# A change to a kernel

A Trainium2 kernel in raw Bass. Each change is traced through the code before it is run; then its result is given, and at the end why.

## The inputs

From the reference program:

~~~python
D_MODEL = 1024
BATCH = 1
SEQ = 1024
DEPTH = 1
D_MIX = D_MODEL
D_A = D_MIX // 2
D_B = D_MIX - D_A
CHUNK = 128
H_A = 4
HD_A = D_A // H_A
H_B = 4
HD_B = D_B // H_B
CONV_W = 31
D_FF = 4 * D_MODEL
IN_COLS = 2 * D_A + 2 * D_B
EPS = 1e-6
DEPTH_2 = 2
N_A_LAYERS = DEPTH_2 // 2
N_B_LAYERS = DEPTH_2 - N_A_LAYERS
QB = 128
DA_HEAD_DIM = 64
DA_HEADS = D_MODEL // (2 * DA_HEAD_DIM)
DA_QK = DA_HEADS * 2 * DA_HEAD_DIM
DA_V = DA_HEADS * 2 * DA_HEAD_DIM
DA_IN = 2 * DA_QK + DA_V + DA_V
LAMBDA_INIT = tuple(0.8 - 0.6 * math.exp(-0.3 * l) for l in range(N_A_LAYERS))
SB_HEAD_DIM = 64
SB_HEADS = D_MODEL // SB_HEAD_DIM
SB_W = SB_HEADS * SB_HEAD_DIM
SB_IN = SB_W + SB_W
ROPE_THETA = 500000.0
ROT_DIM = DA_HEAD_DIM // 4
RMS_EPS = 1e-6
_drawn_inputs = setup_inputs
def setup_inputs(seed=0):
    out = dict(first_inputs(seed))
    for name, value in second_inputs(seed + 1).items():
        if name != "x":
            out[name + "_2"] = value
    return out
def setup_inputs(seed=0):
    import zlib
    import numpy as np
    out = dict(_drawn_inputs(seed))
    spreads = {}
    factors = {'sgu_ln_g': 3.856,
     'sgu_ln_b': 8.0,
     'conv_ln_b': 4.939,
     'a_norm_2': 4.021,
     'a_q_norm_2': 8.0,
     'a_k_norm_2': 8.0,
     'a_lq1_2': 7.542,
     'a_lk1_2': 5.4,
     'a_lk2_2': 4.772,
     'a_subln_2': 6.245,
     'kv_norm_2': 7.005,
     'b_norm_2': 7.102}
    for name, (base, spread) in spreads.items():
        noise = np.random.default_rng([zlib.crc32(name.encode()), seed]).standard_normal(out[name].shape)
        drawn = base * np.exp(spread * noise) if base else spread * noise
        out[name] = __import__('jax').numpy.asarray(drawn.astype(out[name].dtype))
    for name, factor in factors.items():
        out[name] = (out[name] * factor).astype(out[name].dtype)
    return out
~~~

## The kernel

This version passes the check below. Parts that the changes do not touch are left out, as marked.

~~~python
import math
from contextlib import ExitStack
import concourse.bass as bass
from concourse import mybir
F32 = mybir.dt.float32
F16 = mybir.dt.float16
BF16 = mybir.dt.bfloat16
I32 = mybir.dt.int32
ALU = mybir.AluOpType
ACT = mybir.ActivationFunctionType
AX = mybir.AxisListType
P = 128
S = 1024
D = 1024
KT = D // P
NT = S // P
EPS = 1e-6
TAPS = 31
PAD = TAPS - 1
LAM0 = 0.8 - 0.6
NEG = -1.0e30
TINY = 1.0e-30
EXPONENT = 0x7F800000
ROWS = {"norm1_g": 0, "norm2_g": 8, "final_g": 16, "a_norm_2": 24, "kv_norm_2": 32, "b_norm_2": 40,
        "conv_b": 48, "conv_ln_g": 52, "conv_ln_b": 56}
LINE = {"sgu_ln_g": (0, 512), "sgu_ln_b": (512, 512), "a_q_norm_2": (1024, 64), "a_k_norm_2": (1088, 64),
        "a_lq1_2": (1152, 64), "a_lk1_2": (1216, 64), "a_lq2_2": (1280, 64), "a_lk2_2": (1344, 64),
        "a_subln_2": (1408, 128), "sgu_b": (1536, 512)}
class Engine:
    def __init__(self, sem):
        self.sem, self.n, self.ops, self.seen = sem, 0, [], {}
    def wait(self, *marks):
        for m in marks:
            if m is None:
                continue
            sem, value = m
            if self.seen.get(sem.name, 0) < value:
                self.seen[sem.name] = value
                self.ops.append(lambda e, s=sem, v=value: e.wait_ge(s, v))
    def do(self, fn, *after):
        self.wait(*after)
        self.n += 1
        self.ops.append(lambda e: fn(e).then_inc(self.sem, 1))
        return self.sem, self.n
    def go(self, fn, *after):
        self.wait(*after)
        self.ops.append(fn)
    def load(self, ring, fn, *after):
        self.wait(*after)
        ring.count += 16
        self.ops.append(lambda e: fn(e).then_inc(ring.sem, 16))
        return ring.sem, ring.count
class Place:
    def __init__(self, ap, sem=None):
        self.ap, self.sem, self.count, self.free = ap, sem, 0, ()
def block_kernel(nc, A):
    ctx = ExitStack()
    with ctx:
        def sb(name, shape, dt=F32):
            return ctx.enter_context(nc.sbuf_tensor(name, shape, dt))
        def sem(name):
            return ctx.enter_context(nc.semaphore(name))
        PE, AC, DV, PO, SP = (Engine(sem(n)) for n in ("s_pe", "s_act", "s_dve", "s_pool", "s_sp"))
        R0 = sb("R0", [P, 8192])
        R1 = sb("R1", [P, 8192])
        R2 = sb("R2", [P, 8192])
        R3 = sb("R3", [P, 4096 + 4 * (S + PAD)])
        RG = sb("RG", [P, 16384])
# ... lines 69 to 71 left out
        WS = RG[:, 8192:16384]
        ident = sb("ident", [P, P])
        ones = sb("ones", [P, P])
        OV = sb("OV", [P, 2304])
# ... lines 76 to 88 left out
        PB = sb("PB", [P, 256])
# ... lines 90 to 97 left out
        scl = sb("scl", [P, 96])
# ... lines 99 to 101 left out
        PS = ctx.enter_context(nc.psum_tensor("PS", [P, 4096], F32))
        banks = [Place(PS[:, 512 * i:512 * i + 512]) for i in range(8)]
        turn = [0]
        def next_bank(among=range(8)):
            b = banks[among[turn[0] % len(among)]]
            turn[0] += 1
            return b
        xs = nc.dram_tensor("xspill", [P, 8192], F32, kind="Internal").ap()
        xs2 = nc.dram_tensor("xspill2", [P, 8192], F32, kind="Internal").ap()
        columns = [0]
        def column(n=1):
            if columns[0] % 24 + n > 24:
                columns[0] += 24 - columns[0] % 24
            c = 72 + columns[0] % 24
            columns[0] += n
            return scl[:, c:c + n]
        def kept(i):
            return scl[:, 48 + i:49 + i]
        def across(col, m):
            out = column()
            return out, PO.do(lambda e: e.partition_all_reduce(out, col, P, bass.bass_isa.ReduceOp.max), m)
        def factor(inv, top, m, bits=14):
            f = column()
            m = DV.do(lambda e: e.tensor_scalar(inv, top, TINY, 2.0 ** -bits, ALU.max, ALU.mult), m)
            m = DV.do(lambda e: e.tensor_scalar(inv.bitcast(I32), inv.bitcast(I32), EXPONENT, None, ALU.bitwise_and), m)
            return inv, f, DV.do(lambda e: e.reciprocal(f, inv), m)
        def halves(src, high, low, f, m, *after):
            mh = AC.do(lambda e: e.activation(high, src, ACT.Copy, scale=f), m, *after)
            return DV.do(lambda e: e.scalar_tensor_tensor(out=low, in0=src, scalar=f, in1=high, op0=ALU.mult,
                                                          op1=ALU.subtract), mh)
# ... lines 132 to 139 left out
        class Weight:
# ... lines 141 to 156 left out
            def load(self):
                r = self.raw
                self.loaded = SP.load(r, lambda e: e.dma_start(r.ap.rearrange("p (k n) -> p k n", k=self.k), self.src),
                                      *r.free)
            def peak(self):
                col = column()
                m = DV.do(lambda e: e.tensor_reduce(col, self.raw.ap, AX.X, ALU.max, apply_absolute_value=True),
                          self.loaded)
                self.top = across(col, m)
            def convert(self):
                self.inv, f, m = factor(kept(self.i % 3), *self.top)
                flat_h = self.slot.ap.bitcast(F16)
                self.mark = halves(self.raw.ap, flat_h[:, 0:4096], flat_h[:, 4096:8192], f, m, *self.slot.free)
                self.raw.free = (self.mark,)
            def scale(self, key, inv, m=None):
                if key not in self.combined:
                    c = kept(3 + 2 * (self.i % 3) + len(self.combined))
                    m = DV.do(lambda e: e.tensor_tensor(c, self.inv, inv, ALU.mult), m, self.mark)
                    self.combined[key] = (c, m)
                return self.combined[key]
        W = [Weight(i) for i in range(len(order))]
        state = {"loaded": 0, "measured": 0, "converted": 0, "tick": 0}
        def load_next():
            if state["loaded"] < len(W):
                W[state["loaded"]].load()
                state["loaded"] += 1
        def measure_next():
            W[state["measured"]].peak()
            state["measured"] += 1
        def convert_next():
            W[state["converted"]].convert()
            state["converted"] += 1
            if state["loaded"] == 2 or state["converted"] >= state["loaded"]:
                load_next()
        def need(i):
            while state["converted"] <= i:
                if state["measured"] == state["converted"]:
                    measure_next()
                convert_next()
            return W[i]
# ... lines 197 to 228 left out
        def flat(name):
            a = A[name]
            while len(a.shape) > 1 and a.shape[0] == 1:
                a = a[0]
            return a
# ... lines 234 to 250 left out
        for dst, src in smalls:
# ... lines 252 to 254 left out
        G = R3[:, 4096:4096 + 4 * (S + PAD)].rearrange("p (m t) -> p m t", m=4)
        m_pad = DV.do(lambda e: e.memset(G[:, :, 0:PAD], 0.0))
        def evac(eng, fn, bank, mark, *more):
            m = eng.do(fn, mark, *more)
            bank.free = (m,)
            return m
        def view_kt(R):
            return R[:, 0:8192].rearrange("p (k n) -> p k n", k=8)
        def view_tk(R):
            return R[:, 0:8192].rearrange("p (t k n) -> p t k n", t=8, k=8)
        XT = view_kt(R1)
# ... lines 266 to 282 left out
        PE.go(lambda e, b=b: e.transpose(b.ap[:, 0:60], rows_t, ident[0:60, 0:60]), m_id, sm, *b.free)
        m = PE.do(lambda e, b=b: e.transpose(b.ap[:, 128:252], taps_t, ident[0:124, 0:124]))
        DV.do(lambda e, b=b: e.tensor_copy(cols[:, :], b.ap[:, 0:60]), m)
        m_cols = evac(DV, lambda e, b=b: e.tensor_copy(taps, b.ap[:, 128:252]), b, m)
        LB0 = R0[:, 3712:4224]
        HINV = scl[:, 0:6]
# ... lines 289 to 298 left out
        for c, dst in enumerate((lng, lnb, LB0)):
# ... lines 300 to 322 left out
        def stats(n, X, sq, ready, banks_of=range(8), rcol=0):
# ... lines 324 to 328 left out
            b = next_bank(banks_of)
            PE.wait(m2, *b.free)
            for t in range(4):
                for k in range(2):
# ... lines 333 to 342 left out
        dg_free = [()]
        def spread(n, m_rs, banks_of=range(8), rcol=0, src=None):
            r = src if src is not None else (lambda t: rs[:, rcol + 4 * n + t:rcol + 4 * n + t + 1])
            for t in range(4):
                m = DV.do(lambda e, t=t: e.tensor_scalar(dg[:, t, :], ident[:, :], r(t), None, ALU.mult),
                          m_rs, *dg_free[0])
            b = next_bank(banks_of)
            PE.wait(m, *b.free)
            m = PE.do(lambda e: e.matmul(b.ap[:, :], ones[:, :], dg[:, :, :].rearrange("p t q -> p (t q)"),
                                         start=True, stop=True))
            dg_free[0] = (m,)
            return b, m
        def gain(name, k):
            c = ROWS[name] + k
            return cols[:, c:c + 1]
        def apply(n, X, out, g, b, m, *after):
            for k in range(8):
                m = DV.do(lambda e, k=k: e.scalar_tensor_tensor(
                    out=out(k), in0=X[:, k, 512 * n:512 * n + 512].rearrange("p (t q) -> p t q", t=4),
                    scalar=gain(g, k), in1=b.ap[:, :].rearrange("p (t q) -> p t q", t=4),
                    op0=ALU.mult, op1=ALU.mult), m, *after)
            b.free = (m,)
            return m
        def apply_h(n, X, g, b, m, tmp, *after):
            free, got = {}, [None, None]
            def low(k, mt):
                t, key = tmp(k)
                v = lambda a: a.rearrange("p (t q) -> p t q", t=4)
                mh = AC.do(lambda e: e.copy(HT[:, 4 * n:4 * n + 4, 0, k, :], v(t)), mt, *after)
                eng = (DV, PO)[k % 2]
                ml = eng.do(lambda e: e.tensor_tensor(HT[:, 4 * n:4 * n + 4, 1, k, :], v(t), HT[:, 4 * n:4 * n + 4, 0, k, :],
                                                      ALU.subtract), mh)
                free[key] = ml
                got[k % 2] = ml
            wait = []
            for k in range(8):
                t, key = tmp(k)
                mt = DV.do(lambda e, k=k, t=t: e.scalar_tensor_tensor(
                    out=t, in0=X[:, k, 512 * n:512 * n + 512], scalar=gain(g, k), in1=b.ap[:, :],
                    op0=ALU.mult, op1=ALU.mult), m, free.get(key))
                wait.append((k, mt))
                if len(wait) > 2:
                    low(*wait.pop(0))
            b.free = (mt,)
            for w in wait:
                low(*w)
            return DV.do(lambda e: e.tensor_copy(mx[:, 0:1], epst[:, 0:1]), got[0], got[1], m_eps)
        def norm_job(n, X, sq, ready, g, out, after=(), rcol=0):
            got = []
            def first():
                got.append(stats(n, X, sq, ready(), rcol=rcol))
            def second():
                b, m = spread(n, got[0], rcol=rcol)
                if out is None:
                    got[0] = apply_h(n, X, g, b, m, lambda k: (sq[:, k, :], k), *after)
                else:
                    got[0] = apply(n, X, out, g, b, m, *after)
            return got, first, second
        def run(products, inserts):
            for i, f in enumerate(products):
                for g in inserts.get(i, ()):
                    g()
                f()
        HT = R0[:, :].bitcast(F16).rearrange("p (t s k q) -> p t s k q", t=8, s=2, k=8)
        NORM = {"norm1_g": 0, "norm2_g": 1, "a_norm_2": 3, "kv_norm_2": 4, "b_norm_2": 5}
        def h_rhs(k, n, s):
            return HT[:, 4 * n:4 * n + 4, s, k, :]
        def product_t(w, m, n, rhs, ready, among=range(8)):
            b = next_bank(among)
            PE.wait(w.mark, ready, *b.free)
            for k in range(w.k):
                for wp, hs in ((w.high, 0), (w.high, 1), (w.low, 0)):
                    first, last = k == 0 and hs == 0 and wp is w.high, k == w.k - 1 and wp is w.low
                    f = lambda e, k=k, wp=wp, hs=hs, first=first, last=last: e.matmul(
                        b.ap[:, :], wp[:, k, 128 * m:128 * m + 128], rhs(k, n, hs), start=first, stop=last)
                    if last:
                        mark = PE.do(f)
                    else:
                        PE.go(f)
            w.slot.free = (mark,)
            tick(w)
            return b, mark
        def product_n(w, t, lhs, ready, among=range(8)):
            b = next_bank(among)
            PE.wait(w.mark, ready, *b.free)
            for k in range(8):
                for hs, wp in ((0, w.high), (0, w.low), (1, w.high)):
                    first, last = k == 0 and hs == 0 and wp is w.high, k == 7 and hs == 1
                    f = lambda e, k=k, wp=wp, hs=hs, first=first, last=last: e.matmul(
                        b.ap[:, :], lhs(k, t, hs), wp[:, k, :], start=first, stop=last)
                    if last:
                        mark = PE.do(f)
                    else:
                        PE.go(f)
            w.slot.free = (mark,)
            tick(w)
            return b, mark
        def h_lhs(k, t, s):
            return HT[:, t, s, k, :]
        def h_scale(w, norm):
            i = NORM[norm]
            return w.scale(norm, HINV[:, i:i + 1], m_hinv)
        w_val, w_gate, w_v, w_u = W[:4]
        SQ = R3[:, 0:4096].rearrange("p (k n) -> p k n", k=8)
# ... lines 447 to 454 left out
        MIX = view_kt(R2)
        V = R3[:, 0:4096].rearrange("p (t d) -> p t d", t=8)
# ... lines 457 to 461 left out
        def value(m, n):
            vals[(m, n)] = product_t(w_val, m, n, h_rhs, m_h[n])
# ... lines 464 to 476 left out
        def tap(w, m):
            return taps[:, 4 * w + m:4 * w + m + 1]
        def conv_first(m):
            m_conv[m] = (PO if m == 0 else DV).do(lambda e: e.tensor_scalar(MIX[:, 4 + m, :], G[:, m, 0:S], tap(0, m),
                                                        gain("conv_b", m), ALU.mult, ALU.add),
                              m_g[m][0], m_g[m][1], m_pad, m_x0)
        def conv_tap(m, w):
            m_conv[m] = DV.do(lambda e: e.scalar_tensor_tensor(
                out=MIX[:, 4 + m, :], in0=G[:, m, w:w + S], scalar=tap(w, m), in1=MIX[:, 4 + m, :],
                op0=ALU.mult, op1=ALU.add), m_conv[m])
        todo, todo2, SHARE = [], [], 17
        tap_free = [None, None]
        def conv_tap2(m, w):
            j = w % 2
            p = R2[:, 2048 + 1024 * j:3072 + 1024 * j]
            mp = AC.do(lambda e: e.activation(p, G[:, m, w:w + S], ACT.Copy, scale=tap(w, m)), m_g[m][0], m_g[m][1],
                       m_pad, m_x0, tap_free[j])
            m_conv[m] = PO.do(lambda e: e.tensor_tensor(MIX[:, 4 + m, :], MIX[:, 4 + m, :], p, ALU.add), mp, m_conv[m])
            tap_free[j] = m_conv[m]
        def run_taps2(k):
            for _ in range(min(k, len(todo2))):
                todo2.pop(0)()
        def run_taps(k):
            for _ in range(min(k, len(todo))):
                todo.pop(0)()
# ... lines 502 to 539 left out
        for mi in range(4):
# ... lines 541 to 559 left out
        for h in range(4):
            for n in range(2):
                b = next_bank()
                PE.wait(m_sguK, m_bsK, *b.free)
                PE.go(lambda e, b=b, h=h: e.matmul(
                    b.ap[:, :].rearrange("p (c t) -> p c t", c=4), ones[0:1, :],
# ... lines 566 to 577 left out
        for mi in range(4):
# ... lines 579 to 588 left out
        for n in range(2):
            b = next_bank()
            PE.wait(*b.free)
            for mi in range(4):
                for t in range(4):
# ... lines 594 to 601 left out
        MH = R3[:, 0:8192].bitcast(F16).rearrange("p (s k n) -> p s k n", s=2, k=8)
# ... lines 603 to 624 left out
        def residual(b, m, X, k, n, c, *more):
            return evac(DV, lambda e: e.scalar_tensor_tensor(
                out=X[:, k, 512 * n:512 * n + 512], in0=b.ap[:, :], scalar=c, in1=X[:, k, 512 * n:512 * n + 512],
                op0=ALU.mult, op1=ALU.add), b, m, *more)
        def mix_rhs(k, n, s):
            return MH[:, s, k, 512 * n:512 * n + 512]
        SQ = R2[:, 0:4096].rearrange("p (k n) -> p k n", k=8)
        SQn = R2[:, 4096:8192].rearrange("p (k n) -> p k n", k=8)
        m_r = [None, None]
        def out_product(w, k0, mi, n, rhs, ready, X, rec, inv, key):
            def go():
                b, m = product_t(w, mi, n, rhs, ready())
                c, mc = w.scale(key, inv())
                rec[n] = residual(b, m, X, k0 + mi, n, c, mc)
            return go
# ... lines 640 to 651 left out
        FT = R2[:, 0:4096].rearrange("p (k n) -> p k n", k=4)
        FH = [R3[:, 4096 * i:4096 * i + 4096].bitcast(F16).rearrange("p (s k n) -> p s k n", s=2, k=4)
# ... lines 654 to 682 left out
        pend_f = []
        def f_evac(b, m, mi, n, cc, mc, z, cols8):
            v = FT[:, mi, 512 * n:512 * n + 512]
            m = evac(AC, lambda e: e.activation(v, b.ap[:, :], ACT.Relu, scale=cc), b, m, mc, *ft_free[0])
            return DV.do(lambda e: e.tensor_tensor_reduce(v, v, v, 1.0, 0.0, ALU.mult, ALU.max, cols8[:, z:z + 1]), m)
        def split_f(c):
            f_inv[c], f, m = factor(kept(11 + c % 2), *f_top[c])
            got = []
            for n in range(2):
                cs = slice(512 * n, 512 * n + 512)
                got.append(halves(FT[:, :, cs], FH[c % 2][:, 0, :, cs], FH[c % 2][:, 1, :, cs], f, m, *fh_free[c % 2]))
            m_fh[c] = got
            ft_free[0] = (got[1],)
        def down(c, n):
            w = need(2 * c + 8 if c < 7 else 21)
            rhs = lambda k, n, s: FH[c % 2][:, s, k, 512 * n:512 * n + 512]
            fs = [out_product(w, 0, mi, n, rhs, lambda: m_fh[c][n], XT, m_out, lambda: f_inv[c], "f") for mi in range(8)]
            if n == 1:
                fs.append(lambda: fh_free.__setitem__(c % 2, ((PE.sem, PE.n),)))
            return fs
        def x_out(n):
            return lambda k: XT[:, k, 512 * n:512 * n + 512].rearrange("p (t q) -> p t q", t=4)
        def final_jobs(n):
            r = m_out[n]
            old = (PE.sem, PE.n)
            SQa, SQb = (R2[:, 4096:8192], R2[:, 0:4096]) if n == 0 else (R3[:, 0:4096], R3[:, 4096:8192])
            SQa, SQb = (a.rearrange("p (k n) -> p k n", k=8) for a in (SQa, SQb))
            ja, fa, ga = norm_job(n, XT, SQa, lambda: (r, old), "final_g", x_out(n))
            jb, fb, gb = norm_job(n, XT, SQb, lambda: (ja[0], old, *ft_free[0]), "a_norm_2", None, (old,), rcol=8)
            return ja, fa, ga, jb, fb, gb
# ... lines 713 to 727 left out
        QT = view_tk(R2)
        KTt = view_kt(R3)
        VV = R1[:, :].rearrange("p (t d) -> p t d", t=8)
# ... lines 731 to 760 left out
            def turn_it():
                bt = next_bank()
                for h in range(4):
                    m = PE.do(lambda e, h=h: e.transpose(bt.ap[:, 128 * h:128 * h + 128], q[:, 128 * h:128 * h + 128],
                                                         ident[:, :]), mp, *bt.free)
                qkb_free[u % 2] = (m,)
                src = bt.ap[:, :].rearrange("p (h q) -> p h q", h=4)
                dst = QT[:, t, 4 * c:4 * c + 4, :] if which == 0 else KTt[:, 4 * c:4 * c + 4, 128 * t:128 * t + 128]
                return evac(AC, lambda e: e.copy(dst, src), bt, m, m_sqdone if which else m_ffn)
# ... lines 770 to 810 left out
        GG = R0[:, :].rearrange("p (t d) -> p t d", t=8)
# ... lines 812 to 826 left out
        EA = [WS[:, 1024 * i:1024 * i + 1024] for i in range(4)]
        E2 = [WS[:, 4096 + 1024 * i:5120 + 1024 * i] for i in range(2)]
        AT = [WS[:, 6144 + 1024 * i:7168 + 1024 * i].rearrange("p (j q) -> p j q", j=8) for i in range(2)]
        s_free = [banks[0].free + banks[1].free, banks[2].free + banks[3].free]
        units = [(i, h) for i in range(NT) for h in range(8)]
        ea_free = [(), (), (), ()]
        e2_free = [(), ()]
        at_free = [(), ()]
        m_a = {}
        m_at = {}
        at_done = {}
        def score(u):
# ... lines 839 to 841 left out
            for c in range(2):
                z = PS[:, 1024 * c:1024 * c + 1024]
                pr = slice(64 * c, 64 * c + 64)
                PE.wait(m_qk, m_proj, *s_free[c])
                for q in range(0, w, 512):
                    n = min(512, w - q)
# ... lines 848 to 854 left out
                E = EA[u % 4] if c == 0 else E2[u % 2]
# ... lines 856 to 886 left out
        def pv(u):
            i, h = units[u]
            bo = banks[6 + h // 4]
            PE.wait(*m_at[u], m_vv, *bo.free)
            for j in range(i + 1):
                m = PE.do(lambda e, j=j: e.matmul(bo.ap[:, 128 * (h % 4):128 * (h % 4) + 128], AT[u % 2][:, j, :],
# ... lines 893 to 909 left out
        def finish(bt4):
# ... lines 911 to 915 left out
            for t in range(4):
                i = 4 * bt4 + t
                eng = PO if bt4 == 0 or t % 2 else DV
                OO = R2[:, 1024 * i:1024 * i + 1024]
# ... lines 920 to 945 left out
        N = len(units)
# ... lines 947 to 962 left out
        m_work = (PE.sem, PE.n)
        m_work2 = m_ss[7]
        for s_ in slots[1:]:
# ... lines 966 to 970 left out
        SQ = R2[:, 0:4096].rearrange("p (k n) -> p k n", k=8)
        for n in range(2):
            fs = []
            for c in range(2):
                for mi in range(4):
                    def go(n=n, c=c, mi=mi):
                        b, m = product_t(W[30 + c], mi, n, h_rhs, m_ot[n])
                        cc, mc = W[30 + c].scale(n, o_inv[n])
                        m_x3[n] = residual(b, m, X3, 4 * c + mi, n, cc, mc, m_xb)
                    fs.append(go)
            if n == 0:
                run(fs, {4: [lambda: finish_turn(1, mks1, range(8))]})
                m_n0 = (PE.sem, PE.n)
            else:
                r0 = m_x3[0]
                j0, f0, g0 = norm_job(0, X3, SQ, lambda: (r0, m_n0), "kv_norm_2", None, (m_n0,))
                run(fs, {2: [f0], 4: [g0]})
        m_on = (PE.sem, PE.n)
        j1, f1, g1 = norm_job(1, X3, SQ, lambda: (m_x3[1], m_on), "kv_norm_2", None, (m_on,))
        m_h = [j0[0], None]
        spill2 = Place(None, sem("s_spill2"))
        K2 = view_kt(R1)
        V2 = R2[:, :].rearrange("p (t d) -> p t d", t=8)
        for c in range(2):
            order = [(mi, n) for n in range(2) for mi in range(4)] if c == 0 else \
                    [(mi, n) for mi in range(4) for n in range(2)]
            for z, (mi, n) in enumerate(order):
                if c == 0 and z == 1:
                    f1()
                if c == 0 and z == 3:
                    g1()
                    m_h[1] = j1[0]
                w = need(32 + c)
                b, m = product_t(w, mi, n, h_rhs, m_h[n])
                cc, mc = h_scale(w, "kv_norm_2")
                m_k2 = evac(AC, lambda e, b=b, c=c, mi=mi, n=n, cc=cc: e.activation(
                    K2[:, 4 * c + mi, 512 * n:512 * n + 512], b.ap[:, :], ACT.Copy, scale=cc), b, m, mc, m_work)
        m_spill2 = AC.load(spill2, lambda e: e.dma_start(xs2, R3[:, 0:8192]), m_x3[0], m_x3[1])
        m_hv = [None, None]
        ov_tmp = lambda k: (OV[:, 512 * (k % 4):512 * (k % 4) + 512], k % 4)
        m_h2 = []
        for t in range(NT):
            for c in range(2):
                w = need(34 + c)
                b, m = product_n(w, t, h_lhs, m_h[t // 4])
                cc, mc = h_scale(w, "kv_norm_2")
                m_v2 = evac(AC, lambda e, b=b, c=c, t=t, cc=cc: e.activation(
                    V2[:, t, 512 * c:512 * c + 512], b.ap[:, :], ACT.Copy, scale=cc), b, m, mc, m_work)
            if t == 4:
                m_hv[0] = m_t3
                b, m = spread(0, m_h[1])
                m_h2.append(apply_h(0, X3, "b_norm_2", b, m, ov_tmp, m_hv[0]))
            m_t3 = (PE.sem, PE.n)
        m_hv[1] = (PE.sem, PE.n)
        Q2 = view_kt(R3)
        for c in range(2):
            order = [(mi, n) for n in range(2) for mi in range(4)] if c == 0 else \
                    [(mi, n) for mi in range(4) for n in range(2)]
            for z, (mi, n) in enumerate(order):
                if c == 0 and z == 0:
                    b, m = spread(1, m_h[1])
                    m_h2.append(apply_h(1, X3, "b_norm_2", b, m, ov_tmp, m_hv[1]))
                w = need(36 + c)
                b, m = product_t(w, mi, n, h_rhs, m_h2[n])
                cc, mc = h_scale(w, "b_norm_2")
                m_q2 = evac(AC, lambda e, b=b, c=c, mi=mi, n=n, cc=cc: e.activation(
                    Q2[:, 4 * c + mi, 512 * n:512 * n + 512], b.ap[:, :], ACT.Copy, scale=cc), b, m, mc, m_spill2,
                    *m_h2)
        need(39)
        state["hold"] = True
        m_gg2 = []
        for t in range(NT):
            two = [product_n(W[38 + c], t, h_lhs, m_h2[t // 4]) for c in range(2)]
            for c in range(2):
                b, m = two[c]
                cc, mc = h_scale(W[38 + c], "b_norm_2")
                m = evac(AC, lambda e, b=b, c=c, t=t, cc=cc: e.activation(
                    GG[:, t, 512 * c:512 * c + 512], b.ap[:, :], ACT.Silu, scale=cc), b, m, mc, two[1][1])
            m_gg2.append(m)
        m_pr2 = (PE.sem, PE.n)
        need(40)
        over3 = AC.load(over, lambda e: e.dma_start(OV[:, 2048:2176], A["c_ms"]), m_h2[1])
        m_ms = DV.do(lambda e: e.tensor_copy(msb[:, :], OV[:, 2048:2176]), over3, m_pr2)
        EB = [WS[:, 1024 * i:1024 * i + 1024] for i in range(4)]
        EC = [WS[:, 4096 + 1032 * i:4096 + 1032 * i + 1025] for i in range(2)]
        ATs = [OV[:, 0:1024], OV[:, 1024:2048]]
        AT2 = [a.rearrange("p (j q) -> p j q", j=8) for a in ATs]
        m_one = None
        for i in range(2):
            m_one = DV.do(lambda e, i=i: e.memset(EC[i][:, 1024:1025], 1.0), m_pr2)
        units = [(i, h) for i in range(NT) for h in range(16)]
        s_free = [banks[0].free + banks[1].free, banks[2].free + banks[3].free]
        eb_free = [()] * 4
        ec_free = [()] * 2
        at_free = [()] * 2
        m_a, m_at = {}, {}
        def sb_score(u):
            i, h = units[u]
            w = 128 * (i + 1)
            c, lo = u % 2, 1024 - w
            pr = slice(64 * (h % 2), 64 * (h % 2) + 64)
            z = PS[:, 1024 * c:1024 * c + 1024]
            PE.wait(m_k2, m_q2, m_pr2, m_ms, *s_free[c])
            for q in range(0, w, 512):
                n = min(512, w - q)
                PE.go(lambda e, q=q, n=n: e.matmul(z[:, q:q + n], Q2[pr, h // 2, 128 * i:128 * i + 128],
                                                   K2[pr, h // 2, q:q + n], start=True, stop=True))
            m = PE.do(lambda e: e.matmul(z[:, w - 128:w], identb[:, :], msb[:, :], start=False, stop=True,
                                         skip_group_check=True))
            eb, ec = EB[u % 4], EC[u % 2]
            mc = AC.do(lambda e: e.activation(ec[:, lo:1024], z[:, 0:w], ACT.Sigmoid, scale=-0.125), m, *ec_free[u % 2])
            mb = AC.do(lambda e: e.activation(eb[:, 0:w], z[:, 0:w], ACT.Sigmoid, scale=0.125), m, *eb_free[u % 4])
            s_free[c] = (mb,)
            back = lambda a: a[:, lo + 1:1025][:, ::-1]
            md = DV.do(lambda e: e.tensor_tensor_scan(back(ec), back(ec), back(ec), 1.0, ALU.mult, ALU.bypass),
                       mc, m_one)
            m_a[u] = DV.do(lambda e: e.tensor_tensor(eb[:, 0:w], eb[:, 0:w], ec[:, lo + 1:1025], ALU.mult), md, mb)
            ec_free[u % 2] = (m_a[u],)
        def sb_turn(u):
            i, h = units[u]
            mk = []
            for g in range(0, i + 1, 4):
                bt = banks[4 + (g // 4 if i > 3 else u % 2)]
                cnt = min(4, i + 1 - g)
                for j in range(g, g + cnt):
                    m = PE.do(lambda e, j=j, bt=bt: e.transpose(bt.ap[:, 128 * (j % 4):128 * (j % 4) + 128],
                                                               EB[u % 4][:, 128 * j:128 * j + 128], ident[:, :]),
                              m_a[u], *bt.free)
                src = bt.ap[:, 0:128 * cnt].rearrange("p (j q) -> p j q", j=cnt)
                dst = AT2[u % 2][:, g:g + cnt, :]
                if g or (i < 4 and u % 2):
                    mk.append(evac(DV, lambda e, src=src, dst=dst: e.tensor_copy(dst, src), bt, m, *at_free[u % 2]))
                else:
                    mk.append(evac(AC, lambda e, src=src, dst=dst: e.copy(dst, src), bt, m, *at_free[u % 2]))
            eb_free[u % 4] = (m,)
            m_at[u] = mk
        m_gate = {}
        def sb_pv(u):
            i, h = units[u]
            bo = banks[6 + h // 8]
            PE.wait(*m_at[u], m_v2, *bo.free)
            for j in range(i + 1):
                m = PE.do(lambda e, j=j: e.matmul(bo.ap[:, 64 * (h % 8):64 * (h % 8) + 64], AT2[u % 2][:, j, :],
                                                  V2[:, j, 64 * h:64 * h + 64], start=(j == 0), stop=(j == i)))
            at_free[u % 2] = (m,)
            if h % 8 == 7:
                g = h // 8
                m_gate[(i, g)] = evac(DV, lambda e: e.tensor_tensor(
                    GG[:, i, 512 * g:512 * g + 512], bo.ap[:, :], GG[:, i, 512 * g:512 * g + 512], ALU.mult),
                    bo, m, m_gg2[i])
            if h == 15:
                top = column()
                m = DV.do(lambda e: e.tensor_reduce(top, GG[:, i, :], AX.X, ALU.max, apply_absolute_value=True),
                          m_gate[(i, 1)])
                g_top[i] = across(top, m)
        m_gt, g_top, g_inv = {}, {}, {}
        def gate_turn(i, among):
            two = []
            g_inv[i], f, mf = factor(kept(15 + i), *g_top[i])
            for g in range(2):
                b = next_bank(among)
                for k in range(4):
                    m = PE.do(lambda e, b=b, k=k, g=g: e.transpose(
                        b.ap[:, 128 * k:128 * k + 128], GG[:, i, 512 * g + 128 * k:512 * g + 128 * k + 128],
                        ident[:, :]), m_gate[(i, g)], *b.free)
                two.append((b, m))
            for g, (b, m) in enumerate(two):
                v = lambda a: a.rearrange("p (k q) -> p k q", k=4)
                mh = AC.do(lambda e, b=b, g=g: e.activation(HT[:, i, 0, 4 * g:4 * g + 4, :], v(b.ap[:, :]), ACT.Copy,
                                                            scale=f), m, mf, two[1][1])
                m_gt[i] = evac(DV, lambda e, b=b, g=g: e.scalar_tensor_tensor(
                    out=HT[:, i, 1, 4 * g:4 * g + 4, :], in0=v(b.ap[:, :]), scalar=f,
                    in1=HT[:, i, 0, 4 * g:4 * g + 4, :], op0=ALU.mult, op1=ALU.subtract), b, mh)
        N = len(units)
        for u in range(N + 4):
            if u < N:
                sb_score(u)
            if u >= 4:
                sb_pv(u - 4)
                if units[u - 4][1] == 3 and units[u - 4][0] > 0:
                    gate_turn(units[u - 4][0] - 1, (4, 5))
            if 3 <= u < N + 3:
                sb_turn(u - 3)
            if u == N - 1:
                m_lasts = (PE.sem, PE.n)
        XB3 = view_kt(R1)
        xb2 = [Place(None, sem(f"s_xb{i}")) for i in range(4)]
        m_xb2 = [SP.load(xb2[i], lambda e, i=i: e.dma_start(
            XB3[:, :, 256 * i:256 * i + 256], xs2.rearrange("p (k n) -> p k n", k=8)[:, :, 256 * i:256 * i + 256]),
            m_lasts, m_spill2) for i in range(4)]
        OUT = [R3[:, 1024 * i:1024 * i + 1024] for i in range(8)]
        od = A["out"][0].rearrange("(t p) d -> p t d", p=P)
        outs = Place(None, sem("s_out"))
        for s_ in slots[1:]:
            s_.free = ((PE.sem, PE.n), (DV.sem, DV.n))
        need(41)
        for t in range(NT):
            if t == 1:
                gate_turn(7, range(8))
            for c in range(2):
                PE.wait(m_gt[t])
                b, m = product_n(W[40 + c], t, h_lhs, None)
                b2 = next_bank()
                PE.wait(*b2.free, m_xb2[t // 2])
                for k in range(4):
                    m2 = PE.do(lambda e, b2=b2, k=k, c=c, t=t: e.transpose(
# ... lines 1177 to 1183 left out
                SP.load(outs, lambda e, c=c, t=t, o=o: e.dma_start(od[:, t, 512 * c:512 * c + 512], o), m)
        SP.wait((outs.sem, outs.count))
        block = ctx.enter_context(nc.Block())
        @block.sync
        def _(e):
            for f in SP.ops:
                f(e)
        @block.scalar
        def _(e):
            for f in AC.ops:
                f(e)
        @block.vector
        def _(e):
            for f in DV.ops:
                f(e)
        @block.gpsimd
        def _(e):
            for f in PO.ops:
                f(e)
        @block.tensor
        def _(e):
            for f in PE.ops:
                f(e)
_INS = ["x", "norm1_g", "w_in", "sgu_ln_g", "sgu_ln_b", "sgu_w", "sgu_b", "conv_w", "conv_b", "conv_ln_g",
# ... lines 1208 to 1210 left out
def constants():
    import numpy as np
    f = np.float32
    i = np.arange(P)
    row, col = i[:, None], i[None, :]
    half = 8
    inv = np.power(f(500000.0), -np.arange(half, dtype=f) / f(half)).astype(f)
    ang = (np.arange(S, dtype=f)[:, None] * inv[None, :]).astype(f).astype(np.float64)
    cos, sin = np.cos(ang).astype(f), np.sin(ang).astype(f)
    return {
        "c_ident": np.eye(P, dtype=f),
        "c_cent": (np.eye(P) - 1.0 / P).astype(f),
        "c_tril": np.where(col <= row, 1.0, 0.0).astype(f),
        "c_mq": np.where(col > row, NEG, 0.0).astype(f),
        "c_ms": np.where(col >= row, NEG, 0.0).astype(f),
        "c_rope": np.concatenate([cos, cos, -sin, sin], axis=1).astype(f),
    }
def kernel(**inputs):
    import numpy as _np
    import concourse.bacc as _bacc
    from concourse import mybir as _mybir
    from concourse.bass_utils import run_bass_kernel_spmd as _run
    nc = _bacc.Bacc("TRN2", target_bir_lowering=False, num_devices=1)
    arrays, args = {}, {}
    given = {n: _np.ascontiguousarray(inputs[n]) for n in _INS}
    given.update(constants())
    for name, a in given.items():
        arrays[f"in_{name}"] = a
        args[name] = nc.dram_tensor(f"in_{name}", a.shape, _mybir.dt.from_np(a.dtype), kind="ExternalInput").ap()
    args["out"] = nc.dram_tensor("out_dram", (1, S, D), F32, kind="ExternalOutput").ap()
    block_kernel(nc, args)
    r = _run(nc, [arrays], core_ids=[0])
    return r.results[0]["out_dram"]
~~~

## The check

Each version is built for the chip and then run in the instruction-level simulator with its race detector on. The run must end, and the outputs must be finite and agree with the reference within bounds. A version can fail by a data race, a semaphore race, a deadlock, NaN or inf, wrong values, a read of memory that it has not written, or a refusal by the build. The simulator fills memory that was never written with NaN and refuses most reads of bytes that still belong to an earlier tile.

## Change 1, to the kernel above

~~~diff
--- before.py
+++ after.py
@@ -989,8 +989,13 @@
         j1, f1, g1 = norm_job(1, X3, SQ, lambda: (m_x3[1], m_on), "kv_norm_2", None, (m_on,))
         m_h = [j0[0], None]
         spill2 = Place(None, sem("s_spill2"))
-        K2 = view_kt(R1)
-        V2 = R2[:, :].rearrange("p (t d) -> p t d", t=8)
+        K2 = R1[:, :].bitcast(F16).rearrange("p (s k n) -> p s k n", s=2, k=8)
+        V2 = R2[:, :].bitcast(F16).rearrange("p (s t d) -> p s t d", s=2, t=8)
+        def bank_halves(b, m, dst, *after):
+            mh = AC.do(lambda e: e.activation(dst(0), b.ap[:, :], ACT.Copy, scale=2.0 ** -20), m, *after)
+            return evac(DV, lambda e: e.scalar_tensor_tensor(out=dst(1), in0=b.ap[:, :], scalar=2.0 ** -20, in1=dst(0),
+                                                             op0=ALU.mult, op1=ALU.subtract), b, mh)
+        ksc, zsc, nsc, vsc = (scl[:, 6 + 2 * i:8 + 2 * i] for i in range(4))
         for c in range(2):
             order = [(mi, n) for n in range(2) for mi in range(4)] if c == 0 else \
                     [(mi, n) for mi in range(4) for n in range(2)]
@@ -1002,9 +1007,9 @@
                     m_h[1] = j1[0]
                 w = need(32 + c)
                 b, m = product_t(w, mi, n, h_rhs, m_h[n])
-                cc, mc = h_scale(w, "kv_norm_2")
-                m_k2 = evac(AC, lambda e, b=b, c=c, mi=mi, n=n, cc=cc: e.activation(
-                    K2[:, 4 * c + mi, 512 * n:512 * n + 512], b.ap[:, :], ACT.Copy, scale=cc), b, m, mc, m_work)
+                m_k2 = bank_halves(b, m, lambda s, c=c, mi=mi, n=n: K2[:, s, 4 * c + mi, 512 * n:512 * n + 512], m_work)
+            DV.do(lambda e, c=c, w=w: e.tensor_scalar(ksc[:, c:c + 1], w.inv, HINV[:, 4:5], 2.0 ** 37, ALU.mult, ALU.mult),
+                  w.mark)
         m_spill2 = AC.load(spill2, lambda e: e.dma_start(xs2, R3[:, 0:8192]), m_x3[0], m_x3[1])
         m_hv = [None, None]
         ov_tmp = lambda k: (OV[:, 512 * (k % 4):512 * (k % 4) + 512], k % 4)
@@ -1013,16 +1018,17 @@
             for c in range(2):
                 w = need(34 + c)
                 b, m = product_n(w, t, h_lhs, m_h[t // 4])
-                cc, mc = h_scale(w, "kv_norm_2")
-                m_v2 = evac(AC, lambda e, b=b, c=c, t=t, cc=cc: e.activation(
-                    V2[:, t, 512 * c:512 * c + 512], b.ap[:, :], ACT.Copy, scale=cc), b, m, mc, m_work)
+                m_v2 = bank_halves(b, m, lambda s, c=c, t=t: V2[:, s, t, 512 * c:512 * c + 512], m_work)
+                if t == 0:
+                    DV.do(lambda e, c=c, w=w: e.tensor_scalar(vsc[:, c:c + 1], w.inv, HINV[:, 4:5], 2.0 ** 6, ALU.mult,
+                                                              ALU.mult), w.mark)
             if t == 4:
                 m_hv[0] = m_t3
                 b, m = spread(0, m_h[1])
                 m_h2.append(apply_h(0, X3, "b_norm_2", b, m, ov_tmp, m_hv[0]))
             m_t3 = (PE.sem, PE.n)
         m_hv[1] = (PE.sem, PE.n)
-        Q2 = view_kt(R3)
+        Q2 = R3[:, 0:8192].bitcast(F16).rearrange("p (s k n) -> p s k n", s=2, k=8)
         for c in range(2):
             order = [(mi, n) for n in range(2) for mi in range(4)] if c == 0 else \
                     [(mi, n) for mi in range(4) for n in range(2)]
@@ -1032,10 +1038,11 @@
                     m_h2.append(apply_h(1, X3, "b_norm_2", b, m, ov_tmp, m_hv[1]))
                 w = need(36 + c)
                 b, m = product_t(w, mi, n, h_rhs, m_h2[n])
-                cc, mc = h_scale(w, "b_norm_2")
-                m_q2 = evac(AC, lambda e, b=b, c=c, mi=mi, n=n, cc=cc: e.activation(
-                    Q2[:, 4 * c + mi, 512 * n:512 * n + 512], b.ap[:, :], ACT.Copy, scale=cc), b, m, mc, m_spill2,
-                    *m_h2)
+                m_q2 = bank_halves(b, m, lambda s, c=c, mi=mi, n=n: Q2[:, s, 4 * c + mi, 512 * n:512 * n + 512],
+                                   m_spill2, *m_h2)
+            m = DV.do(lambda e, c=c, w=w: e.tensor_scalar(zsc[:, c:c + 1], w.inv, HINV[:, 5:6], ksc[:, c:c + 1],
+                                                          ALU.mult, ALU.mult), w.mark)
+            m_z = DV.do(lambda e, c=c: e.tensor_scalar(nsc[:, c:c + 1], zsc[:, c:c + 1], -1.0, None, ALU.mult), m)
         need(39)
         state["hold"] = True
         m_gg2 = []
@@ -1050,73 +1057,104 @@
         m_pr2 = (PE.sem, PE.n)
         need(40)
         over3 = AC.load(over, lambda e: e.dma_start(OV[:, 2048:2176], A["c_ms"]), m_h2[1])
+        identh = OV[:, 2176:2240].bitcast(F16)
+        DV.do(lambda e: e.tensor_copy(identh, ident[:, :]), m_h2[1])
         m_ms = DV.do(lambda e: e.tensor_copy(msb[:, :], OV[:, 2048:2176]), over3, m_pr2)
-        EB = [WS[:, 1024 * i:1024 * i + 1024] for i in range(4)]
-        EC = [WS[:, 4096 + 1032 * i:4096 + 1032 * i + 1025] for i in range(2)]
-        ATs = [OV[:, 0:1024], OV[:, 1024:2048]]
-        AT2 = [a.rearrange("p (j q) -> p j q", j=8) for a in ATs]
+        EB = [WS[:, 1024 * i:1024 * i + 1024] for i in range(3)]
+        EC = [WS[:, 3072 + 1025 * i:3072 + 1025 * i + 1025] for i in range(4)]
+        AH = [c[:, 0:1024].bitcast(F16).rearrange("p (s n) -> p s n", s=2) for c in EC]
+        AT2 = [OV[:, 1024 * i:1024 * i + 1024].bitcast(F16).rearrange("p (s j q) -> p s j q", s=2, j=8) for i in range(2)]
         m_one = None
-        for i in range(2):
-            m_one = DV.do(lambda e, i=i: e.memset(EC[i][:, 1024:1025], 1.0), m_pr2)
+        for i in range(4):
+            m_one = DV.do(lambda e, i=i: e.memset(EC[i][:, 1024:1025], 2.0 ** 14), m_pr2)
         units = [(i, h) for i in range(NT) for h in range(16)]
         s_free = [banks[0].free + banks[1].free, banks[2].free + banks[3].free]
-        eb_free = [()] * 4
-        ec_free = [()] * 2
+        eb_free = [()] * 3
+        ec_free = [()] * 4
         at_free = [()] * 2
         m_a, m_at = {}, {}
         def sb_score(u):
             i, h = units[u]
             w = 128 * (i + 1)
-            c, lo = u % 2, 1024 - w
+            c, lo, g = u % 2, 1024 - w, h // 8
             pr = slice(64 * (h % 2), 64 * (h % 2) + 64)
             z = PS[:, 1024 * c:1024 * c + 1024]
             PE.wait(m_k2, m_q2, m_pr2, m_ms, *s_free[c])
             for q in range(0, w, 512):
                 n = min(512, w - q)
-                PE.go(lambda e, q=q, n=n: e.matmul(z[:, q:q + n], Q2[pr, h // 2, 128 * i:128 * i + 128],
-                                                   K2[pr, h // 2, q:q + n], start=True, stop=True))
+                for a, b in ((0, 0), (0, 1), (1, 0)):
+                    PE.go(lambda e, q=q, n=n, a=a, b=b: e.matmul(
+                        z[:, q:q + n], Q2[pr, a, h // 2, 128 * i:128 * i + 128], K2[pr, b, h // 2, q:q + n],
+                        start=(a + b == 0), stop=(a == 1)))
             m = PE.do(lambda e: e.matmul(z[:, w - 128:w], identb[:, :], msb[:, :], start=False, stop=True,
                                          skip_group_check=True))
-            eb, ec = EB[u % 4], EC[u % 2]
-            mc = AC.do(lambda e: e.activation(ec[:, lo:1024], z[:, 0:w], ACT.Sigmoid, scale=-0.125), m, *ec_free[u % 2])
-            mb = AC.do(lambda e: e.activation(eb[:, 0:w], z[:, 0:w], ACT.Sigmoid, scale=0.125), m, *eb_free[u % 4])
+            eb, ec, ah = EB[u % 3], EC[u % 4], AH[u % 4]
+            mc = AC.do(lambda e: e.activation(ec[:, lo:1024], z[:, 0:w], ACT.Sigmoid, scale=nsc[:, g:g + 1]), m, m_z,
+                       *ec_free[u % 4])
+            mb = AC.do(lambda e: e.activation(eb[:, 0:w], z[:, 0:w], ACT.Sigmoid, scale=zsc[:, g:g + 1]), m,
+                       *eb_free[u % 3])
             s_free[c] = (mb,)
             back = lambda a: a[:, lo + 1:1025][:, ::-1]
             md = DV.do(lambda e: e.tensor_tensor_scan(back(ec), back(ec), back(ec), 1.0, ALU.mult, ALU.bypass),
                        mc, m_one)
-            m_a[u] = DV.do(lambda e: e.tensor_tensor(eb[:, 0:w], eb[:, 0:w], ec[:, lo + 1:1025], ALU.mult), md, mb)
-            ec_free[u % 2] = (m_a[u],)
+            mp = DV.do(lambda e: e.tensor_tensor(eb[:, 0:w], eb[:, 0:w], ec[:, lo + 1:1025], ALU.mult), md, mb)
+            todo_split.append((u, mp))
+        todo_split = []
+        def sb_split():
+            u, mp = todo_split.pop(0)
+            w = 128 * (units[u][0] + 1)
+            eb, ah = EB[u % 3], AH[u % 4]
+            mh = AC.do(lambda e: e.copy(ah[:, 0, 0:w], eb[:, 0:w]), mp)
+            m_a[u] = (PO if u % 2 else DV).do(lambda e: e.tensor_tensor(ah[:, 1, 0:w], eb[:, 0:w], ah[:, 0, 0:w],
+                                                                        ALU.subtract), mh, mp)
+            eb_free[u % 3] = (m_a[u],)
         def sb_turn(u):
             i, h = units[u]
-            mk = []
-            for g in range(0, i + 1, 4):
-                bt = banks[4 + (g // 4 if i > 3 else u % 2)]
-                cnt = min(4, i + 1 - g)
-                for j in range(g, g + cnt):
-                    m = PE.do(lambda e, j=j, bt=bt: e.transpose(bt.ap[:, 128 * (j % 4):128 * (j % 4) + 128],
-                                                               EB[u % 4][:, 128 * j:128 * j + 128], ident[:, :]),
-                              m_a[u], *bt.free)
-                src = bt.ap[:, 0:128 * cnt].rearrange("p (j q) -> p j q", j=cnt)
-                dst = AT2[u % 2][:, g:g + cnt, :]
-                if g or (i < 4 and u % 2):
-                    mk.append(evac(DV, lambda e, src=src, dst=dst: e.tensor_copy(dst, src), bt, m, *at_free[u % 2]))
+            n = i + 1
+            both = i < 4
+            bts = [banks[4 + u % 2]] * 2 if both else [banks[4], banks[5]]
+            PE.wait(m_a[u], *bts[0].free, *bts[1].free)
+            ms = []
+            for s_ in range(2):
+                bt = bts[s_].ap.bitcast(F16)[:, (512 * s_ if both else 0):]
+                for j in range(n):
+                    f = lambda e, j=j, bt=bt, s_=s_: e.transpose(bt[:, 128 * j:128 * j + 128],
+                                                                 AH[u % 4][:, s_, 128 * j:128 * j + 128], identh)
+                    m = PE.do(f)
+                ms.append(m)
+            if both:
+                src = bts[0].ap.bitcast(F16).rearrange("p (s j q) -> p s j q", s=2, j=4)[:, :, 0:n, :]
+                dst = AT2[u % 2][:, :, 0:n, :]
+                if u % 2:
+                    m_at[u] = [evac(DV, lambda e: e.tensor_copy(dst, src), bts[0], m, *at_free[u % 2])]
                 else:
-                    mk.append(evac(AC, lambda e, src=src, dst=dst: e.copy(dst, src), bt, m, *at_free[u % 2]))
-            eb_free[u % 4] = (m,)
-            m_at[u] = mk
+                    m_at[u] = [evac(AC, lambda e: e.copy(dst, src), bts[0], m, *at_free[u % 2])]
+            else:
+                v = lambda b: b.ap.bitcast(F16).rearrange("p (j q) -> p j q", j=8)[:, 0:n, :]
+                m_at[u] = [evac(AC, lambda e: e.copy(AT2[u % 2][:, 0, 0:n, :], v(bts[0])), bts[0], ms[0], *at_free[u % 2]),
+                           evac(DV, lambda e: e.tensor_copy(AT2[u % 2][:, 1, 0:n, :], v(bts[1])), bts[1], ms[1],
+                                *at_free[u % 2])]
+            ec_free[u % 4] = (m,)
         m_gate = {}
         def sb_pv(u):
             i, h = units[u]
             bo = banks[6 + h // 8]
             PE.wait(*m_at[u], m_v2, *bo.free)
             for j in range(i + 1):
-                m = PE.do(lambda e, j=j: e.matmul(bo.ap[:, 64 * (h % 8):64 * (h % 8) + 64], AT2[u % 2][:, j, :],
-                                                  V2[:, j, 64 * h:64 * h + 64], start=(j == 0), stop=(j == i)))
+                for a, b in ((0, 0), (0, 1), (1, 0)):
+                    f = lambda e, j=j, a=a, b=b: e.matmul(
+                        bo.ap[:, 64 * (h % 8):64 * (h % 8) + 64], AT2[u % 2][:, a, j, :], V2[:, b, j, 64 * h:64 * h + 64],
+                        start=(j + a + b == 0), stop=(j == i and a == 1))
+                    if j == i and a == 1:
+                        m = PE.do(f)
+                    else:
+                        PE.go(f)
             at_free[u % 2] = (m,)
             if h % 8 == 7:
                 g = h // 8
-                m_gate[(i, g)] = evac(DV, lambda e: e.tensor_tensor(
-                    GG[:, i, 512 * g:512 * g + 512], bo.ap[:, :], GG[:, i, 512 * g:512 * g + 512], ALU.mult),
+                m_gate[(i, g)] = evac(DV, lambda e: e.scalar_tensor_tensor(
+                    out=GG[:, i, 512 * g:512 * g + 512], in0=bo.ap[:, :], scalar=vsc[:, g:g + 1],
+                    in1=GG[:, i, 512 * g:512 * g + 512], op0=ALU.mult, op1=ALU.mult),
                     bo, m, m_gg2[i])
             if h == 15:
                 top = column()
@@ -1145,6 +1183,8 @@
         for u in range(N + 4):
             if u < N:
                 sb_score(u)
+            if 1 <= u < N + 1:
+                sb_split()
             if u >= 4:
                 sb_pv(u - 4)
                 if units[u - 4][1] == 3 and units[u - 4][0] > 0:
@@ -1222,7 +1262,7 @@
         "c_cent": (np.eye(P) - 1.0 / P).astype(f),
         "c_tril": np.where(col <= row, 1.0, 0.0).astype(f),
         "c_mq": np.where(col > row, NEG, 0.0).astype(f),
-        "c_ms": np.where(col >= row, NEG, 0.0).astype(f),
+        "c_ms": np.where(col >= row, -1.0e36, 0.0).astype(f),
         "c_rope": np.concatenate([cos, cos, -sin, sin], axis=1).astype(f),
     }
 def kernel(**inputs):
~~~

### Trace

1. Inventory, in diff order.
 - K2 (R1) and V2 (R2) become fp16 high/low pairs. `bank_halves` replaces the ACT evacuations, and `ksc, zsc, nsc, vsc` take scl columns 6..13.
 - Q2 (R3) becomes a pair. zsc and nsc are computed, with m_z as their mark.
 - identh goes to OV words 2176..2239. EB has 3 slots, EC has 4, AH lies over EC, AT2 is fp16 in OV, and the memset value becomes 2^14.
 - sb_score uses three products and AP scales. `sb_split` is new.
 - sb_turn transposes fp16 into banks 4/5, sb_pv uses three products, and the gate applies vsc. The loop calls sb_split, and c_ms becomes -1e36.

2. Do the K2/V2/Q2 sizes and regions hold? R1 is 8192 words = 16384 fp16 = 2·8·1024; V2 and Q2 have the same total. High halves take words 0..4095 and low halves 4096..8191. V2 at t=0 now touches words 4096..4607, earlier than before. The upper half of R2 held attention rows for i≥4, and `finish_turn(1, ...)` reads them into HT. The n=1 products wait `m_ot[n]` and precede these V products on PE, and matmuls complete in program order. SQ in R2 0:4096 is last used by j1. PE waited `m_h[1]` for K products with n=1, ahead of every V product. No overlap remains. Q2 keeps `m_spill2, *m_h2` on its ACT write, and the DVE write follows mh.

3. Is the bank released safely in `bank_halves`? ACT reads the bank after m; DVE reads it after mh and becomes b.free. The two readers never overlap, so the collision the Trainium skill describes on its PSUM page does not arise. DVE has one PSUM input and an SBUF in1, which is legal. The `dst` lambdas bind c, mi, n, t as defaults, and b is a function argument. The later marks m_k2, m_q2, m_v2 are DVE marks; each covers its ACT write through mh.

4. Could fp16 overflow? `factor` brings each weight's maximum to 2^14..2^15. For random data the rms is near 2^12 for weights and 2^9.8 for h, so a 1024-term sum has deviation near 2^26.8. Times 2^-20 this is about 110, with peaks of some hundreds against 65504. The normalised h carries a nearly uniform large gain. The margin is large, though statistical.

5. Scale algebra. Stored q·k carries 2^-40. zsc = inv_q·HINV5·inv_k·HINV4·2^37, and 2^37 = 2^40/8 gives the old 0.125. nsc is its negative. Column c serves weights 32+c and 36+c, and g = h//8 selects the same eight heads. For V, 2^20·2^-14 = 2^6, as vsc has. The mask is -1e36 in bf16, and if zsc is about 2^-17, the argument is about -7e30: finite, sigmoid 0 or 1.

6. Are the new scalars written and ordered? `w.inv` is kept(i%3), overwritten by the conversion of W[i+3]. ksc reads W[32].inv after the last product of that weight. Could `tick` already have converted W[35]? The body of tick is left out. The printed V loop alternates W[34] and W[35]; if a tick on 35 could convert 37 before the last use of 34, it would replace a slot still used by 34. A tick therefore appears limited to weights close above w, and a w+3 conversion on w's own tick is not shown. vsc is taken at t=0, early enough.

7. RAW on DVE itself: the VectorE page of the Trainium skill says queue order does not secure a scalar operand. ksc is read after the `apply_h` tail waited on later DVE marks. zsc→nsc passes m. vsc is read after DVE waited m_one, a later count. HINV's mark was waited by earlier `h_scale` calls. ACT waits m_z, the last of the four writes. scl 6..13 is disjoint from HINV 0..5, kept 48..70 and column 72..95; uses in lines left out are unseen.

8. Slot layout in WS: EB 0..3071, EC i=3 from 6147 to 7171, under 8192. The earlier EC already reached 6152, in the same second half, and writes follow m_pr2. AH uses words 0..1023 of each EC, so word 1024 keeps 2^14. The scan rewrites word 1024 with 1.0·2^14, unchanged. The result eb·ec is at most 2^14, which fp16 holds.

9. Trips. u=0: score fills EB0/EC0; at iteration 1, score(1), then split(0): the ACT copy waits mp(0) and overwrites EC0 after its last reader; DVE writes the low half. At iteration 3, turn(0) sets ec_free[0]; at iteration 4, score(4) waits it. eb_free[0] is set at iteration 1 and score(3) uses it. Middle u=70: EC2, EB1, GpSimd or DVE by parity, both operands in SBUF. Last: at u=N=128, split pops 127; turn(127) is at 130 and pv(127) at 131. Every wait refers to something emitted earlier: score(u) needs turn(u-4), and turn(u-3) needs split(u-3), emitted at iteration u-2. No cycle.

10. `units` has 8·16 = 128 entries, so step 9's final numbers stand. For w=128, EC reads lo+1..1024, all written by the sigmoid or the memset.

11. fp16 transposes. Input, identh and output are all fp16; 64 OV words hold 128 values, and 2176+64 ≤ 2304. identh is written on DVE before m_ms, which PE waits in sb_score. For i<4, both planes share a 1024-fp16 bank: 512·1 + 128·4 = 1024. For i=7 each plane fills its bank. Each run starts on a word and is even in length, so the 2-byte pair writing on the PSUM page places elements correctly. Evacuation of bank 4 by ACT waits ms[0] while PE writes bank 5. Both frees are waited before reuse, gate_turn's included.

12. AT2 is 2048 fp16 per slot, and at_free follows the last pv matmul. pv starts at j=a=b=0 and stops at j=i, a=1. Its start clears bits of completed heads only. In score, start is on (0,0); the mask product adds to the latest block. After the loop, slots[1:] wait PE and DVE counts; the GpSimd and ACT work on WS is covered because turn waits m_a.

13. Weighing: no fault follows from the printed lines. The riskiest access is ACT's fp16 write over EC, closed by `mp` ordering the copy after the last fp32 read and by `ec_free[u % 4] = (m,)` after the transposes. Residual doubt lies in w.inv against the unseen tick, unseen scl columns, and fp16 range. The forecast is a pass.

Verdict before the run: it passes the check (chance of passing: 80 in 100).

### Result

The version passed the check.

## Why change 1 passed

A near version produced NaN or inf:

~~~text
NonfiniteError: RG has 152 nonfinite elements, 0.927734375%
~~~

From that version to this one:

~~~diff
--- before.py
+++ after.py
@@ -1096,5 +1096,5 @@
             s_free[c] = (mb,)
             back = lambda a: a[:, lo + 1:1025][:, ::-1]
-            md = DV.do(lambda e: e.tensor_tensor_scan(back(ec), back(ec), back(ec), 2.0 ** 14, ALU.mult, ALU.bypass),
+            md = DV.do(lambda e: e.tensor_tensor_scan(back(ec), back(ec), back(ec), 1.0, ALU.mult, ALU.bypass),
                        mc, m_one)
             mp = DV.do(lambda e: e.tensor_tensor(eb[:, 0:w], eb[:, 0:w], ec[:, lo + 1:1025], ALU.mult), md, mb)
~~~

The place that the near version breaks is the fp16 range of the attention weights. `sb_split` copies `eb` into `ah`, which is fp16, so the factor 2^14 must enter exactly once. It enters through `e.memset(EC[i][:, 1024:1025], 2.0 ** 14)`. `back(ec)` starts at that word, so the scan's first step is its initial value times 2^14. With initial 1.0 the state starts at 2^14, and later sigmoid factors of at most 1 only lower it. The product with `eb` is at most 2^14, inside fp16.

The near version passed 2^14 as the initial value too, so the state started at 2^28. Any weight above about 2^-12 then exceeds 65504 when copied to fp16. The message reports RG with 152 nonfinite elements. AH lies over EC, in WS, which is part of RG, so this is likely the high half written by `e.copy(ah[:, 0, 0:w], eb[:, 0:w])`. The share 0.927734375% fits 152 of 16384, a 128 by 128 block, the shape of a copy at i = 0.

The descaling agrees: `vsc` carries 2^6, which is 2^20 from `bank_halves` times 2^-14 from the scan. The rule comes from the code's arithmetic and the message.

The trace in hindsight. Step 8 decided it: "The scan rewrites word 1024 with 1.0·2^14, unchanged", with the bound of 2^14 on the product. Step 5 closed the matching 2^6 in `vsc`. The trace ranked the fp16 write over EC as the riskiest access for its ordering; the near run shows that its range mattered as much, which step 8 had covered. Step 4's deviation near 2^26.8 and step 5's "zsc is about 2^-17" are estimates that the printed lines do not fix; step 6 guessed at `tick`, whose body is left out. The pass settles, in the simulator and for these inputs, the doubts over `w.inv`, the scl columns and the fp16 range of `bank_halves`. Nothing here was run on a chip.

To carry over. When a scan's product is rescaled to fit fp16, count every place the scale enters, both the initial value and a seeded element, and check that the largest result fits fp16 and that the later descaling divides by exactly that factor.
